# Order of the opening DMA loads on the sync queue in the delta-net chunk phase (`dn_chunks`)

A Trainium2 kernel in raw Bass, reviewed for correctness before it was run.

## The reference

~~~python
import jax, jax.numpy as jnp
from jax import lax
import numpy as np
D_MODEL = 1024
BATCH = 1
SEQ = 1024
DEPTH = 2
N_META = 16
CONV_WIDTH = 4
NORM_EPS = 1e-6
RG_WIDTH = 2 * D_MODEL
RG_BLOCK = 256
RG_BLOCKS = RG_WIDTH // RG_BLOCK
RG_C = 8.0
DN_HEAD_DIM = 128
DN_QK_HEADS = D_MODEL // DN_HEAD_DIM
DN_V_HEADS = 2 * DN_QK_HEADS
DN_QK_WIDTH = DN_QK_HEADS * DN_HEAD_DIM
DN_V_WIDTH = DN_V_HEADS * DN_HEAD_DIM
DN_CONV_CH = 2 * DN_QK_WIDTH + DN_V_WIDTH
DN_PROJ = DN_CONV_CH + DN_V_WIDTH + 4 * DN_V_HEADS
CHUNK = 64
N_A_LAYERS = (DEPTH + 1) // 2
N_B_LAYERS = DEPTH // 2
kernel_name = "hybrid_rglru_gdn_meta_encoder"
def rms_norm(x, w):
    xf = x.astype(jnp.float32)
    y = xf * lax.rsqrt(jnp.mean(xf * xf, axis=-1, keepdims=True) + NORM_EPS)
    return (y * w.astype(jnp.float32)).astype(x.dtype)
def l2_norm(x):
    return x * lax.rsqrt(jnp.sum(x * x, axis=-1, keepdims=True) + NORM_EPS)
def dwconv(x, w):
    k, c = w.shape
    return lax.conv_general_dilated(
        x, w.astype(x.dtype)[:, None, :], window_strides=(1,),
        padding=[((k - 1) // 2, k // 2)],
        dimension_numbers=("NWC", "WIO", "NWC"), feature_group_count=c)
def linear_recurrence(a, b):
    def combine(l, r):
        return l[0] * r[0], r[0] * l[1] + r[1]
    _, h = lax.associative_scan(combine, (a, b), axis=1)
    return h
def rglru_mixer(y, w_in, conv_w, conv_b, gate_w, gate_b, lam, w_out):
    bsz, t, _ = y.shape
    xb, zb = jnp.split(y @ w_in, 2, axis=-1)
    xb = dwconv(xb, conv_w) + conv_b.astype(y.dtype)
    xf = xb.astype(jnp.float32)
    xh = xb.reshape(bsz, t, RG_BLOCKS, RG_BLOCK)
    outs = []
    for d in range(2):
        gates = jnp.einsum("btnc,gncm->gbtnm", xh, gate_w[d].astype(y.dtype)) \
            + gate_b[d][:, None, None].astype(y.dtype)
        r = jax.nn.sigmoid(gates[0].astype(jnp.float32)).reshape(bsz, t, RG_WIDTH)
        i = jax.nn.sigmoid(gates[1].astype(jnp.float32)).reshape(bsz, t, RG_WIDTH)
        log_a = -RG_C * jax.nn.softplus(-lam[d].astype(jnp.float32)) * r
        a = jnp.exp(log_a)
        b = jnp.sqrt(-jnp.expm1(2.0 * log_a)) * (i * xf)
        if d == 1:
            h = jnp.flip(linear_recurrence(jnp.flip(a, 1), jnp.flip(b, 1)), 1)
        else:
            h = linear_recurrence(a, b)
        outs.append(h)
    o = (outs[0] + outs[1]) * jax.nn.silu(zb.astype(jnp.float32))
    return o.astype(y.dtype) @ w_out
def chunk_gated_delta(q, k, v, g, beta):
    c = q.shape[3]
    dv = v.shape[-1]
    incl = jnp.tril(jnp.ones((c, c), dtype=bool))
    strict = jnp.tril(jnp.ones((c, c), dtype=bool), -1)
    gc = jnp.cumsum(g, axis=-1)
    diff = gc[..., :, None] - gc[..., None, :]
    decay = jnp.exp(jnp.where(incl, diff, -jnp.inf))
    kb = k * beta[..., None]
    a_mat = jnp.where(strict, jnp.einsum("bhnid,bhnjd->bhnij", kb, k) * decay, 0.0)
    eye = jnp.eye(c, dtype=q.dtype)
    rhs = jnp.concatenate([v * beta[..., None], kb * jnp.exp(gc)[..., None]], axis=-1)
    sol = lax.linalg.triangular_solve(a_mat + eye, rhs, left_side=True, lower=True,
                                      unit_diagonal=True)
    u, w = sol[..., :dv], sol[..., dv:]
    qk = jnp.einsum("bhnid,bhnjd->bhnij", q, k) * decay
    q_dec = q * jnp.exp(gc)[..., None]
    k_tail = k * jnp.exp(gc[..., -1:] - gc)[..., None]
    g_tot = jnp.exp(gc[..., -1])
    def step(s, inp):
        u_n, w_n, qk_n, qd_n, kt_n, gt_n = inp
        v_new = u_n - jnp.einsum("bhck,bhkv->bhcv", w_n, s)
        o = jnp.einsum("bhck,bhkv->bhcv", qd_n, s) + jnp.einsum("bhcj,bhjv->bhcv", qk_n, v_new)
        s = s * gt_n[..., None, None] + jnp.einsum("bhck,bhcv->bhkv", kt_n, v_new)
        return s, o
    bsz, hh = q.shape[0], q.shape[1]
    s0 = jnp.zeros((bsz, hh, q.shape[-1], dv), q.dtype)
    xs = tuple(jnp.moveaxis(z, 2, 0) for z in (u, w, qk, q_dec, k_tail, g_tot))
    _, o = lax.scan(step, s0, xs)
    return jnp.moveaxis(o, 0, 2)
def delta_direction(q, k, v, g, beta, reverse):
    bsz, t, hh, _ = q.shape
    n_pad = (-t) % CHUNK
    arrs = [q, k, v, g, beta]
    if reverse:
        arrs = [jnp.flip(z, 1) for z in arrs]
    lo, hi = (0, n_pad) if reverse else (n_pad, 0)
    arrs = [jnp.pad(z, [(0, 0), (lo, hi)] + [(0, 0)] * (z.ndim - 2)) for z in arrs]
    tp = t + n_pad
    nc = tp // CHUNK
    qc, kc, vc = [z.reshape(bsz, nc, CHUNK, hh, -1).transpose(0, 3, 1, 2, 4) for z in arrs[:3]]
    gcn, bc = [z.reshape(bsz, nc, CHUNK, hh).transpose(0, 3, 1, 2) for z in arrs[3:]]
    o = chunk_gated_delta(qc, kc, vc, gcn, bc)
    o = o.transpose(0, 2, 3, 1, 4).reshape(bsz, tp, hh, -1)[:, lo:tp - hi]
    return jnp.flip(o, 1) if reverse else o
def deltanet_mixer(y, w_in, conv_w, a_log, dt_bias, norm_w, w_out):
    bsz, t, _ = y.shape
    proj = y @ w_in
    qkv, z, ab = jnp.split(proj, [DN_CONV_CH, DN_CONV_CH + DN_V_WIDTH], axis=-1)
    qkv = jax.nn.silu(dwconv(qkv, conv_w))
    q, k, v = jnp.split(qkv, [DN_QK_WIDTH, 2 * DN_QK_WIDTH], axis=-1)
    rep = DN_V_HEADS // DN_QK_HEADS
    q = l2_norm(q.reshape(bsz, t, DN_QK_HEADS, DN_HEAD_DIM).astype(jnp.float32)) * (DN_HEAD_DIM ** -0.5)
    k = l2_norm(k.reshape(bsz, t, DN_QK_HEADS, DN_HEAD_DIM).astype(jnp.float32))
    q = jnp.repeat(q, rep, axis=2)
    k = jnp.repeat(k, rep, axis=2)
    v = v.reshape(bsz, t, DN_V_HEADS, DN_HEAD_DIM).astype(jnp.float32)
    ab = ab.astype(jnp.float32)
    a_in = ab[..., :2 * DN_V_HEADS].reshape(bsz, t, 2, DN_V_HEADS)
    b_in = ab[..., 2 * DN_V_HEADS:].reshape(bsz, t, 2, DN_V_HEADS)
    g = -jnp.exp(a_log.astype(jnp.float32)) * jax.nn.softplus(a_in + dt_bias.astype(jnp.float32))
    beta = jax.nn.sigmoid(b_in)
    o_f = delta_direction(q, k, v, g[:, :, 0], beta[:, :, 0], reverse=False)
    o_b = delta_direction(q, k, v, g[:, :, 1], beta[:, :, 1], reverse=True)
    o = rms_norm(o_f + o_b, norm_w) * jax.nn.silu(z.reshape(bsz, t, DN_V_HEADS, DN_HEAD_DIM).astype(jnp.float32))
    return o.reshape(bsz, t, DN_V_WIDTH).astype(y.dtype) @ w_out
def setup_inputs(seed: int = 0) -> dict:
    key = jax.random.key(seed)
    ks = jax.random.split(key, 16)
    nrm = jax.random.normal
    f32 = jnp.float32
    a0 = jax.random.uniform(ks[8], (N_A_LAYERS, 2, RG_WIDTH), f32, 0.9, 0.999)
    dt = jax.random.uniform(ks[13], (N_B_LAYERS, 2, DN_V_HEADS), f32, 0.001, 0.1)
    return {
        "x": nrm(ks[0], (BATCH, SEQ, D_MODEL), f32),
        "meta_tokens": nrm(ks[1], (N_META, D_MODEL), f32),
        "norm_w": 1.0 + 0.1 * nrm(ks[2], (DEPTH, 2, D_MODEL), f32),
        "rg_w_in": nrm(ks[3], (N_A_LAYERS, D_MODEL, 2 * RG_WIDTH), f32) * D_MODEL ** -0.5,
        "rg_conv_w": nrm(ks[4], (N_A_LAYERS, CONV_WIDTH, RG_WIDTH), f32) * CONV_WIDTH ** -0.5,
        "rg_conv_b": 0.01 * nrm(ks[5], (N_A_LAYERS, RG_WIDTH), f32),
        "rg_gate_w": nrm(ks[6], (N_A_LAYERS, 2, 2, RG_BLOCKS, RG_BLOCK, RG_BLOCK), f32) * RG_BLOCK ** -0.5,
        "rg_gate_b": 0.1 * nrm(ks[7], (N_A_LAYERS, 2, 2, RG_BLOCKS, RG_BLOCK), f32),
        "rg_lambda": jnp.log(a0) - jnp.log1p(-a0),
        "rg_w_out": nrm(ks[9], (N_A_LAYERS, RG_WIDTH, D_MODEL), f32) * RG_WIDTH ** -0.5,
        "dn_w_in": nrm(ks[10], (N_B_LAYERS, D_MODEL, DN_PROJ), f32) * D_MODEL ** -0.5,
        "dn_conv_w": nrm(ks[11], (N_B_LAYERS, CONV_WIDTH, DN_CONV_CH), f32) * CONV_WIDTH ** -0.5,
        "dn_a_log": jnp.log(jax.random.uniform(ks[12], (N_B_LAYERS, 2, DN_V_HEADS), f32, 1.0, 16.0)),
        "dn_dt_bias": jnp.log(jnp.expm1(dt)),
        "dn_norm_w": 1.0 + 0.1 * nrm(ks[14], (N_B_LAYERS, DN_HEAD_DIM), f32),
        "dn_w_out": nrm(ks[15], (N_B_LAYERS, DN_V_WIDTH, D_MODEL), f32) * DN_V_WIDTH ** -0.5,
    }
def reference(x, meta_tokens, norm_w, rg_w_in, rg_conv_w, rg_conv_b, rg_gate_w, rg_gate_b,
              rg_lambda, rg_w_out, dn_w_in, dn_conv_w, dn_a_log, dn_dt_bias, dn_norm_w, dn_w_out):
    bsz = x.shape[0]
    meta = jnp.broadcast_to(meta_tokens.astype(x.dtype)[None], (bsz, N_META, x.shape[-1]))
    h = jnp.concatenate([meta, x], axis=1)
    for i in range(DEPTH):
        y = rms_norm(h, norm_w[i, 0])
        j = i // 2
        if i % 2 == 0:
            y = rglru_mixer(y, rg_w_in[j], rg_conv_w[j], rg_conv_b[j], rg_gate_w[j],
                            rg_gate_b[j], rg_lambda[j], rg_w_out[j])
        else:
            y = deltanet_mixer(y, dn_w_in[j], dn_conv_w[j], dn_a_log[j], dn_dt_bias[j],
                               dn_norm_w[j], dn_w_out[j])
        h = h + rms_norm(y, norm_w[i, 1])
    return h[:, N_META:]
_drawn_inputs = setup_inputs
def setup_inputs(seed=0):
    import zlib
    import numpy as np
    out = dict(_drawn_inputs(seed))
    spreads = {}
    factors = {}
    for name, (base, spread) in spreads.items():
        noise = np.random.default_rng([zlib.crc32(name.encode()), seed]).standard_normal(out[name].shape)
        drawn = base * np.exp(spread * noise) if base else spread * noise
        out[name] = __import__('jax').numpy.asarray(drawn.astype(out[name].dtype))
    for name, factor in factors.items():
        out[name] = (out[name] * factor).astype(out[name].dtype)
    return out
~~~

## The kernel before

This version passed the check below.

Parts that the change does not touch are left out, as marked.

~~~python
import math
from contextlib import ExitStack
import numpy as np
import concourse.bass as bass
from concourse import mybir
F32 = mybir.dt.float32
F32R = mybir.dt.float32r
ALU = mybir.AluOpType
ACT = mybir.ActivationFunctionType
P = 128
D = 1024
KT = D // P
SEQ, META = 1024, 16
T = SEQ + META
CH = 104
NC = T // CH
PIECES = [(0, 416), (416, 416), (832, 208)]
EVEN = [(0, 348), (348, 346), (694, 346)]
AB_PIECES = [(6, (0, 512)), (7, (512, 512)), (3, (1024, 16))]
CPB = 4
W = 2048
WT = W // P
RG_BLOCKS = 8
QK_HEADS = 8
V_HEADS = 16
EPS = 1e-6
LEVELS = 7
UNIT = KT * P
FIRST_COLUMNS = (W // 2, 0, W, W + P)
A_CONV, A_GATEB = 0, 64
B_NORM, B_CONVB, B_LAM, B_DNNORM = 0, 32, 48, 80
class Phase(ExitStack):
# ... lines 33 to 36 left out
    def semaphore(self, name):
        self.sems.append(self.enter_context(self.nc.semaphore(name)))
        return self.sems[-1]
    @property
    def passed(self):
        if not self._passed:
            self._passed.append(self.semaphore("passed"))
        return self._passed[0]
    def counter(self, name, per=0, start=1, ahead=0, given=0):
        self.counters.append(Sem(self.semaphore(name), per, start, ahead, given))
        return self.counters[-1]
    def block(self):
        if self.counters:
            with self.nc.Block() as block:
                def begin(e, which):
                    for k in self.counters[which::5]:
                        e.sem_inc(k.sem, k.start + k.given)
# ... lines 54 to 78 left out
def build(nc, x, meta_tokens, norm_w, rg_w_in, rg_conv_w, rg_conv_b, rg_gate_w, rg_gate_b, rg_lambda,
          rg_w_out, dn_w_in, dn_conv_w, dn_a_log, dn_dt_bias, dn_norm_w, dn_w_out, out):
    with ExitStack() as top:
        def sb(stack, name, shape, dt=F32, **side):
            return stack.enter_context(nc.sbuf_tensor(name, shape, dt, **side))
# ... lines 84 to 87 left out
        h_dram = nc.dram_tensor("h_scratch", (KT, P, T), F32, kind="Internal").ap()
        o_dram = nc.dram_tensor("o_scratch", (WT, P, T), F32, kind="Internal").ap()
        rows_dram = nc.dram_tensor("rows_scratch", (2, 2 * V_HEADS, T), F32, kind="Internal").ap()
        nq_dram = nc.dram_tensor("nq_scratch", (QK_HEADS, NC, CH, 8 * CH), F32, kind="Internal").ap()
        qk_dram = nc.dram_tensor("qk_scratch", (2 * QK_HEADS, P, T), F32, kind="Internal").ap()
        z_dram = nc.dram_tensor("z_scratch", (V_HEADS, P, T), F32, kind="Internal").ap()
        krow_dram = nc.dram_tensor("krow_scratch", (QK_HEADS, CH, NC * P), F32, kind="Internal").ap()
        vrow_dram = nc.dram_tensor("vrow_scratch", (QK_HEADS, CH, NC * 2 * P), F32, kind="Internal").ap()
        ps = top.enter_context(nc.psum_tensor("ps", [P, 8, 512], F32))
# ... lines 97 to 157 left out
def setup(nc, sb, ps, c, x, meta_tokens, norm_w, rg_conv_w, rg_conv_b, rg_gate_b, rg_lambda,
          dn_conv_w, dn_norm_w, ht):
    with Phase(nc) as s:
        prow = sb(s, "prow", [P, 3, P])
        ROWS = 4
# ... lines 163 to 165 left out
        sem = lambda n: s.semaphore(n)
# ... lines 167 to 328 left out
def norms(nc, sb, ps, c, tag, h_dram, yt, ysum, post, pre, yhi, ylo, out=None, h=None, ab=None, first=None,
          lead=None):
    par = c["par"]
    with Phase(nc) as s:
        ht = sb(s, tag + "_h", [P, KT, T]) if h is None else h
        sq = sb(s, tag + "_sq", [P, 2, T])
        RN, TMP = (1, 3) if lead else (2, 4)
        rn = sb(s, tag + "_rn", [P, RN, T])
        tmp = sb(s, tag + "_tmp", [P, TMP, T]) if pre is not None else None
        ROWS = 4
        orow = sb(s, tag + "_orow", [CH, ROWS, D]) if out is not None else None
        groups = ((0, NC),) if out is None else ((0, NC // 2), (NC // 2, NC))
        sem = lambda n: s.semaphore(tag + n)
# ... lines 342 to 496 left out
class Weights:
    def __init__(self, nc, sb, s, tag, parts, act_units=0, ahead=0, room=None, come=0, given=None):
# ... lines 499 to 506 left out
        self.split = s.counter(tag + "_w_split", per, 2, ahead, given)
    def load(self, e, n, j, *pairs, gone=0):
        e.wait_ge(self.split.sem, self.split.at(n, j - 1 - gone))
        hold(e, self.passed)
# ... lines 511 to 553 left out
def rg_loop(nc, sb, ps, c, yhi, ylo, room, w_in, gate_w, o_dram, w_out, y, ysum, twin, o_raw):
    with Phase(nc) as s:
# ... lines 556 to 567 left out
        S = lambda name, per=0, start=1: s.counter("rg_" + name, per, start)
# ... lines 569 to 580 left out
        o_in = [s.semaphore(f"rgo_o_in{k}") for k in range(WT - 2)]
        hi_done, lo_dve, lo_pool = (s.semaphore("rgo_" + name) for name in ("ohi", "olo_dve", "olo_pool"))
# ... lines 583 to 587 left out
        LAST = RG_BLOCKS - 1
        OPU = 4
        BY_POOL = range(5, 11)
        BY_DVE = [0, 1, 2, 3, 4, 11, 12, 13, 14, 15]
        DT = [(d, t) for d in (1, 0) for t in range(2)]
        X0, X1, G0, G1, Z0, Z1 = range(6)
        @block.sync
        def _(e):
# ... lines 596 to 618 left out
            def out_columns(n, j):
                wo.load(e, n, j, (lambda r: r.rearrange("p (k m) -> p k m", k=OPU),
                                  out_cols[:, j, :, bass.ds(n * 2 * P, 2 * P)]))
            def load(*ks):
                for k in ks:
                    e.dma_start(o_src[k], o_dram[k]).then_inc(o_in[k], 16)
# ... lines 625 to 889 left out
        def _(e):
            def taps_in(n):
                e.wait_ge(taps.sem, taps.at(n, 0))
                taps_of = par[:, 0, A_CONV:A_CONV + 64].rearrange("p (j t) -> p j t", t=WT)
                e.tensor_copy(dpar[:, :, :], taps_of[:, 1:4, bass.ds(n * 2, 2)]).then_inc(dpar_done.sem, 1)
                e.wait_ge(dpar_done.sem, dpar_done.at(n, 1))
            def convolve(n, t, these=(1, 2, 3)):
# ... lines 897 to 967 left out
def dn_project(nc, sb, ps, c, t, yhi, ylo, room, w_in, row_consts, rows_dram, qk_dram, krow_dram, vrow_dram, z_dram,
               nq_dram):
    AB, HD = 4 * V_HEADS, 2 * V_HEADS
    with Phase(nc) as s:
# ... lines 972 to 977 left out
        RING = 5
# ... lines 979 to 998 left out
        sem = lambda n: s.semaphore("ab_" + n)
# ... lines 1000 to 1004 left out
        S = lambda name, per=0, start=1: s.counter("dp_" + name, per, start)
# ... lines 1006 to 1021 left out
        OFF = (*FIRST_COLUMNS, 2 * W, 2 * W + P)
        MUL = (P, P, 2 * P, 2 * P, 2 * P, 2 * P)
# ... lines 1024 to 1027 left out
        def _(e):
            cols = w_in[0].rearrange("(k p) m -> p k m", p=P)
            gc_rows = rows_dram[1].rearrange("(d h) t -> d h t", d=2)
            def load(n, j):
                wt.load(e, n, j, (lambda r: r.rearrange("p (k m) -> p k m", k=KT),
                                  cols[:, :, bass.ds(n * MUL[j] + OFF[j], P)]))
# ... lines 1034 to 1041 left out
            def store_qk(n, i):
                e.wait_ge(normed.sem, normed.at(n, i + 1))
                hold(e, s.passed)
                e.dma_start(qk_dram.rearrange("a p t -> p a t")[:, bass.ds(n * 2 + i, 1), :],
                            qk[:, i:i + 1, :]).then_inc(qk_out[i].sem, 16)
            def store_rows(n, dram, rows, groups, done):
                e.wait_ge(row_done.sem, row_done.at(n, groups))
                hold(e, s.passed)
                e.dma_start(dram.rearrange("n c x -> c n x")[:, bass.ds(n, 1), :], rows).then_inc(done.sem, 16)
            def store_z(n, i):
                e.wait_ge(z_out.sem, z_out.at(n, 2 * i + 2))
                hold(e, s.passed)
                e.dma_start(z_dram.rearrange("a p t -> p a t")[:, bass.ds(n * 2 + i, 1), :],
                            zs[:, i:i + 1, :]).then_inc(z_st[i].sem, 16)
            def store_nq(n, *chunks):
                for k in chunks:
# ... lines 1058 to 1068 left out
            def turn(n, last, first=False):
                ahead = (lambda j: None) if last else (lambda j: load(n + 1, j))
                if not first:
                    load_decays(n)
                load(n, 4), load(n, 5)
                if first:
                    store_tables()
# ... lines 1076 to 1079 left out
                store_qk(n, 1)
                store_rows(n, krow_dram, krow.rearrange("c k m -> c (k m)").unsqueeze(1), 3, krow_out)
                store_nq(n, 0, 1)
                ahead(2)
# ... lines 1084 to 1086 left out
                ahead(3)
                store_rows(n, vrow_dram, vrow.rearrange("c k r m -> c (k r m)").unsqueeze(1), 8, vrow_out)
                store_nq(n, 6, 7, 8, 9)
                store_z(n, 1)
# ... lines 1091 to 1100 left out
        def _(e):
# ... lines 1102 to 1105 left out
            def turn(n, last):
                def strengths(*chunks):
                    for k in chunks:
                        e.wait_ge(nb_done.sem, nb_done.at(n, k + 1))
                        for d in range(2):
                            v = nq[k % RING][:, d, 0]
                            ins = e.tensor_tensor(v, v, bcol[:, d, step_of(k, d), :].unsqueeze(2)
                                                  .to_broadcast([CH, 2, CH]), ALU.mult)
                        ins.then_inc(nt_done.sem, 1)
# ... lines 1115 to 1126 left out
        def _(e):
# ... lines 1128 to 1148 left out
            def keys_by_tokens(n, q):
# ... lines 1150 to 1154 left out
                for i in range(min(4, NC - 4 * q)):
                    ins = e.transpose(ps[0:CH, 6 + q % 2, i * P:(i + 1) * P], qk[:, 0, cs(4 * q + i)],
                                      c["ident"][:, :])
                ins.then_inc(turned.sem, 1)
# ... lines 1159 to 1168 left out
            def products(n, k):
# ... lines 1170 to 1172 left out
                else:
                    e.wait_ge(raw_done.sem, raw_done.at(n, k - 1))
                e.matmul(ps[0:CH, 7 - k % 2, 0:2 * CH], qk[:, 0, cs(k)], qk[:, :, cs(k)], start=True, stop=True) \
                    .then_inc(gram.sem, 1)
            def strengths_by_tokens():
# ... lines 1178 to 1266 left out
        def _(e):
            e.wait_ge(pad_done.sem, pad_done.at(0, 1))
            def turn(n, first=False):
# ... lines 1270 to 1288 left out
                def square(i):
                    e.wait_ge(silu.sem, silu.at(n, i + 1))
                    if i == 0:
                        e.wait_ge(gm_done.sem, gm_done.at(n, 0))
                        e.wait_ge(picked.sem, picked.at(n, 0))
                    e.activation(sq[:, i, :], qk[:, i, :], ACT.Square, scale=0.5).then_inc(sq_done.sem, 1)
                def logs(i):
                    e.wait_ge(normed.sem, normed.at(n, i - 1))
# ... lines 1297 to 1312 left out
                def z(i):
                    e.wait_ge(tile.sem, tile.at(n, i + 5))
                    e.wait_ge(z_st[i].sem, z_st[i].at(n, 0))
                    for src, dst in even_parts(ps, 3 * i, zs[:, i, :]):
                        e.activation(dst, src, ACT.Tanh, scale=0.5).then_inc(z_tanh.sem, 1)
                def keys_out(q):
# ... lines 1319 to 1321 left out
                    k0, k1 = 4 * q, min(4 * q + 4, NC)
                    e.activation(krow[:, k0:k1, :].rearrange("p a m -> p (a m)"),
                                 ps[0:CH, 6 + q % 2, 0:(k1 - k0) * P], ACT.Copy).then_inc(row_done.sem, 1)
                def values_out(q):
                    e.wait_ge(turned.sem, turned.at(n, q + 4))
                    if q == 0:
                        e.wait_ge(vrow_out.sem, vrow_out.at(n, 0))
                    e.activation(vrow[:, 2 * q:2 * q + 2, :, :].rearrange("p a b m -> p (a b m)"),
                                 ps[0:CH, q % 3, :], ACT.Copy, scale=0.25).then_inc(row_done.sem, 1)
                def products_out(*chunks):
# ... lines 1332 to 1406 left out
        def _(e):
            conv_w = par[:, 2, :].rearrange("p (j t) -> p j t", t=32)
            def columns(n):
                e.wait_ge(nt_done.sem, nt_done.at(n, 0))
                e.tensor_copy(gcol[:, :, :, :], t["gc"][:, :, :, bass.ds(n * 2, 2)]).then_inc(cols_done.sem, 1)
                e.tensor_copy(bcol[:, :, :, :], t["beta"][:, :, :, bass.ds(n * 2, 2)]).then_inc(cols_done.sem, 1)
            def swaps():
                first = c["level_mask"][:, 0, :, 0:CH]
# ... lines 1415 to 1422 left out
            def inputs():
                e.wait_ge(consts_in, 32)
                e.wait_ge(ab_t, 1)
                for k0, k1 in ((0, 8), (8, NC)):
                    src = ps[0:CH, 6 + k0 // 8, 0:(k1 - k0) * AB].rearrange("p (k m) -> p k m", m=AB)
                    e.tensor_tensor(xa[:, k0:k1, :], src[:, :, 0:HD],
                                    consts[:, 0, :].unsqueeze(1).to_broadcast([CH, k1 - k0, HD]), ALU.add) \
                        .then_inc(dve, 1)
            def strengths():
# ... lines 1432 to 1435 left out
                for dd in range(2):
                    ea = consts[:, 2, dd * V_HEADS:(dd + 1) * V_HEADS].unsqueeze(1).to_broadcast([CH, NC, V_HEADS])
                    e.scalar_tensor_tensor(g_tok[:, dd, :, :], turned_d(spv, dd), -1.0, ea, ALU.mult, ALU.mult) \
                        .then_inc(dve, 1)
# ... lines 1440 to 1455 left out
            def turn(n, first=False):
                e.tensor_copy(dpar[:, :, 0:1], conv_w[:, :, bass.ds(n + 8, 1)]).then_inc(dpar_done.sem, 1)
                e.tensor_copy(dpar[:, :, 1:2], conv_w[:, :, bass.ds(n, 1)]).then_inc(dpar_done.sem, 1)
                e.tensor_copy(dpar[:, :, 2:4], conv_w[:, :, bass.ds(n * 2 + 16, 2)]).then_inc(dpar_done.sem, 1)
                if not first:
                    columns(n)
# ... lines 1462 to 1470 left out
                def norm(i):
                    e.wait_ge(rn_done.sem, rn_done.at(n, i + 1))
                    e.tensor_tensor(qk[:, i, :], qk[:, i, :], rn[:, i, :], ALU.mult).then_inc(normed.sem, 1)
                def z(i):
                    e.wait_ge(z_tanh.sem, z_tanh.at(n, 2 * i + 2))
                    for src, dst in even_parts(ps, 3 * i, zs[:, i, :]):
                        e.scalar_tensor_tensor(dst, dst, 1.0, src, ALU.add, ALU.mult).then_inc(z_out.sem, 1)
                def differences(*chunks):
# ... lines 1479 to 1487 left out
                def systems(*chunks):
                    for k in chunks:
# ... lines 1490 to 1493 left out
                        if k >= 2:
                            e.wait_ge(qkt_done.sem, qkt_done.at(n, k - 1))
                        e.tensor_tensor(gm[:, b], raw[:, k].unsqueeze(1).to_broadcast([CH, 2, 2, CH]),
                                        c["gram_mask"][:, :, :, :], ALU.mult).then_inc(gm_done.sem, 1)
                        e.wait_ge(gm_done.sem, gm_done.at(n, k + 1))
                        e.wait_ge(e_done.sem, e_done.at(n, k + 1))
                        e.wait_ge(nq_out[k % RING].sem, nq_out[k % RING].at(n, 16 * (k // RING)))
                        for q, done in enumerate((nb_done, qkt_done)):
                            e.tensor_tensor(nq[k % RING][:, :, q],
                                            gm[:, b, :, q, :].unsqueeze(2).to_broadcast([CH, 2, 2, CH]),
                                            ex[:, k], ALU.mult).then_inc(done.sem, 1)
                def pairs():
                    e.tensor_tensor(near, raw[:, :, 0, :], t["swap"].unsqueeze(1).to_broadcast([CH, NC, CH]),
                                    ALU.mult).then_inc(picked.sem, 1)
                    e.wait_ge(picked.sem, picked.at(n, 1))
                    e.tensor_reduce(next_to, near, mybir.AxisListType.X, ALU.add).then_inc(picked.sem, 1)
                    e.wait_ge(picked.sem, picked.at(n, 2))
                    for d in range(2):
                        order = slice(None) if d == 0 else slice(None, None, -1)
                        v = t["pair"][:, d, :, bass.ds(n * 2, 2)]
                        e.tensor_tensor(v, v, next_to[:, order].unsqueeze(2).to_broadcast([CH, NC, 2]), ALU.mult) \
                            .then_inc(picked.sem, 1)
                if first:
# ... lines 1517 to 1548 left out
def dn_chunks(nc, sb, ps, c, tabs, qk_dram, krow_dram, vrow_dram, z_dram, nq_dram, rows_dram, o_dram,
              w_out, placed, base, y, ysum, asq):
    PAIRS = NC // 2
    TURNS = QK_HEADS // 2
    STEPS = 2 * NC
    SLOTS = LEVELS + 2
    YS, ZS = LEVELS + 1, LEVELS + 1
    PIECES_AT = {0: (0, 0), 2: (0, 1), 3: (0, 2), 4: (0, 3), 5: (1, 0), 6: (1, 1), 7: (1, 2), 8: (1, 3)}
    LN_AT, EXP_AT, SCALE_AT, GATE_AT = [3, 4, 5, 6, 8], [2, 3, 4, 5, 7], [3, 4, 5, 6, 8], [4, 5, 6, 7, 8]
    m4 = 4 * CH
    with Phase(nc) as s:
# ... lines 1560 to 1563 left out
        head = {k: sb(s, "head_" + k, [P if k == "gt" else CH, 2, 2, NC, 2])
                for k in ("eg", "tail", "gt", "beta", "pair")}
        krow = sb(s, "krow", [CH, 2, NC, P])
        v_at = (nc.sbuf_base + 31) // 32 * 32
        vrow = sb(s, "vrow", [CH, 2, NC, 2, P])
        nhr = sb(s, "nhr", [CH, 4, 4, CH], F32R)
        uu, zz = sb(s, "uu", [CH, 2, 4, CH], F32R), sb(s, "zz", [CH, 2, 4, CH], F32R)
        pp = sb(s, "pp", [CH, 2, 2, 4, CH], F32R)
        twos = sb(s, "twos", [CH, 2, 4 * CH + 2], F32R)
        q_at = (nc.sbuf_base + 31) // 32 * 32
        qk = sb(s, "c_qk", [P, 2, 2, T])
        z_at = (nc.sbuf_base + 31) // 32 * 32
        zs = sb(s, "c_zs", [P, 2, 2, T])
        o_at = (nc.sbuf_base + 31) // 32 * 32
        vo = sb(s, "c_vo", [P, 2, 2, T])
# ... lines 1579 to 1581 left out
        LAST, OPU = TURNS - 1, 4
        K, V, Q, Z, O, N = ([at + 4 * T * i for i in range(n)] for at, n in (
            (base + 4 * T * (KT + 2), 2), (v_at, 10), (q_at, 4), (z_at, 4), (o_at, 4), (n_at, 8)))
        assert K[1] + 4 * T <= v_at and V[9] + 4 * T <= q_at
        EARLY, MIDDLE = (0, 1, 2, 3), (4, 5)
        ORDER = (0, 1, 12, 13, 2, 3, 4, 5, 6, 7, 8, 9, 10, 11, 14, 15)
# ... lines 1588 to 1594 left out
        S = lambda name, per=0, start=1: s.counter("dn_" + name, per, start)
        each = lambda name, k=1: S(name, k * STEPS)
        eye_done, heads = S("eye"), S("heads", 12)
        qk_in, krow_in, vrow_in, z_in = ([S(f"{name}_in{i}", 16, 16) for i in (0, 1)]
                                         for name in ("qk", "krow", "vrow", "z"))
        c_in = [S(f"c_in{i}", 16 * STEPS, 16) for i in (0, 1)]
        nq_in, nt_done = [S(f"nq_in{i}", 64, 16) for i in range(NC)], each("nt", 2)
# ... lines 1602 to 1608 left out
        o_in = [s.semaphore(f"dno_o_in{k}") for k in range(12)]
        hi_done, lo_done = s.semaphore("dno_ohi"), s.semaphore("dno_olo")
# ... lines 1611 to 1619 left out
        def nth(g, i, k):
            return g // 2 * 2 * k + 2 * i + g % 2 + 1
        def inner(g, first):
            return g // NC * (NC - 1) + g % NC + (0 if first else 1)
        def late(g):
            return g // NC * PAIRS + g % NC - PAIRS + 1
        def both(g, v):
            a, b = chunk(g, 0), chunk(g, 1)
            return v[:, a:b + 1:b - a] if a < b else v[:, a:(b - 1 if b else None):b - a]
        def period(p, steps, pre, inverse, state, finish, final, extra=lambda *_: None):
            lo, hi = steps
            for l in range(SLOTS):
                for g in (2 * p, 2 * p + 1):
                    if lo <= g < hi:
                        inverse(g, l + 1)
                for g in (2 * p + 2, 2 * p + 3):
                    if lo <= g < hi:
                        pre(g, l)
                if l in PIECES_AT:
                    g = 2 * p - 2 + PIECES_AT[l][0]
                    if lo <= g < hi:
                        state(g, PIECES_AT[l][1])
                g = {6: 2 * p - 2, 1: 2 * p - 3}.get(l)
                if g is not None and lo <= g < hi and g % NC >= PAIRS:
                    finish(g)
                if p >= 6 and p % PAIRS in (1, 2):
                    final((p - 6) // PAIRS, SLOTS * (p % PAIRS - 1) + l)
                extra(p, l)
        def turn(n, last, tables, *parts, extra=lambda *_: None):
            for p in range(3, 2 * PAIRS + 3):
                if p % PAIRS == 3 and not (last and p > PAIRS):
                    tables(p // PAIRS + 1)
                period(p, (0, STEPS if last else STEPS + 8), *parts, extra=extra)
        def program(e, tables, make, extra):
            parts = make(0)
            tables(0, 0)
            for p in (-1, 0, 1, 2):
                period(p, (0, 2 * p + 4), *parts)
            with e.Fori(0, TURNS - 1) as n:
                turn(n, False, lambda h: tables(n, h), *make(n))
            turn(LAST, True, lambda h: tables(LAST, h), *make(LAST), extra=extra)
        nothing = lambda *_: None
        @block.sync
        def _(e):
            rows = rows_dram[0].rearrange("(d h) t -> d h t", d=2)
            def load(n, h):
                i = h % 2
                if h >= 2:
                    e.wait_ge(om.sem, om.at(n, (h - 2) * NC + NC))
                    e.wait_ge(kt_done.sem, kt_done.at(n, (h - 2) * NC + NC))
                    e.wait_ge(gated.sem, gated.at(n, (h - 2) * 5 + 5))
                hold(e, s.passed)
                e.dma_start(qk[:, i], qk_dram.rearrange("a p t -> p a t")[:, bass.ds(n * 4 + 2 * h, 2), :]) \
                    .then_inc(qk_in[i].sem, 16)
                e.dma_start(krow[:, i].rearrange("c k m -> c (k m)").unsqueeze(1),
                            krow_dram.rearrange("n c x -> c n x")[:, bass.ds(n * 2 + h, 1), :]) \
                    .then_inc(krow_in[i].sem, 16)
                e.dma_start(vrow[:, i].rearrange("c k r m -> c (k r m)").unsqueeze(1),
                            vrow_dram.rearrange("n c x -> c n x")[:, bass.ds(n * 2 + h, 1), :]) \
                    .then_inc(vrow_in[i].sem, 16)
                e.dma_start(zs[:, i], z_dram.rearrange("a p t -> p a t")[:, bass.ds(n * 4 + 2 * h, 2), :]) \
                    .then_inc(z_in[i].sem, 16)
            def store(n, h):
                e.wait_ge(gated.sem, gated.at(n, 5 * h + 5))
                hold(e, s.passed)
                e.dma_start(o_dram.rearrange("a p t -> p a t")[:, bass.ds(n * 4 + 2 * h, 2), :], vo[:, h]) \
                    .then_inc(o_out[h].sem, 16)
            def load_systems(n, g):
                if g >= NC:
                    e.wait_ge(om.sem, om.at(n, g - NC + 1))
                hold(e, s.passed)
                for d in range(2):
                    src = nq_dram.rearrange("n k c (d x) -> c n k d x", d=2)
                    e.dma_start(nq[:, g % NC, d].rearrange("c q r i -> c (q r i)").unsqueeze(1),
                                src[:, bass.ds(n * 2 + g // NC, 1), chunk(g, d), d, :]).then_inc(nq_in[g % NC].sem, 16)
            def decay_rows(n, g):
                b = g % 2
                if g >= 2:
                    e.wait_ge(om.sem, om.at(n, g - 1))
                hold(e, s.passed)
                for d in range(2):
                    src = rows[d][bass.ds(n * 4 + g // NC * 2, 2), cs(g, d)]
                    e.dma_start(qd[:, b, 2 * d:2 * d + 2, :], src.partition_broadcast(P)) \
                        .then_inc(c_in[b].sem, 16)
            out_cols = w_out[0].rearrange("(u k p) m -> p u k m", p=P, k=OPU)
            def out_columns(n, j):
                wo.load(e, n, j, (lambda r: r.rearrange("p (k m) -> p k m", k=OPU),
                                  out_cols[:, j, :, bass.ds(n * 2 * P, 2 * P)]))
            def out_rows(*ks):
                for k in ks:
                    e.dma_start(o_src[k], o_dram[k]).then_inc(o_in[k], 16)
            def turn(n, last):
                for p in range(3, 2 * PAIRS + 3):
                    if p == 8 and not last:
                        store(n, 0)
                        load(n, 2)
                    if p == 7 and last:
                        out_columns(0, 0), out_columns(0, 1)
                        for i in range(2):
                            e.wait_ge(o_out[i].sem, o_out[i].at(LAST, 0))
                        e.wait_ge(om.sem, om.at(LAST, NC))
                        e.wait_ge(kt_done.sem, kt_done.at(LAST, NC))
                        out_rows(0, 1)
                    for g in (2 * p + 4, 2 * p + 5):
                        if not last or g < STEPS:
                            load_systems(n, g)
                    for g in (2 * p, 2 * p + 1):
                        if not last or g < STEPS:
                            decay_rows(n, g)
                    if p == 8 and last:
                        e.wait_ge(om.sem, om.at(LAST, NC + PAIRS))
                        out_rows(2, 3)
                if not last:
                    store(n, 1)
                    load(n, 3)
            for g in (0, 1):
                load_systems(0, g)
            load(0, 0)
            for g in range(2, NC):
                load_systems(0, g)
            for g in range(6):
                decay_rows(0, g)
                if g == 1:
                    load(0, 1)
            with e.Fori(0, TURNS - 1) as n:
                turn(n, False)
            turn(LAST, True)
            e.wait_ge(tb_done.sem, tb_done.at(LAST, STEPS))
            out_rows(4, 5)
            e.wait_ge(om.sem, om.at(LAST, STEPS))
            e.wait_ge(kt_done.sem, kt_done.at(LAST, STEPS))
            out_rows(6, 7)
            out_columns(0, 2)
            out_rows(8, 9, 10, 11)
            out_columns(0, 3)
            with e.Fori(1, KT // 2) as n:
                for j in range(4):
                    out_columns(n, j)
        @block.gpsimd
        def _(e):
            eye = c["ident"][0:CH, 0:CH].unsqueeze(1).to_broadcast([CH, 4, CH])
            for b in range(2):
                e.tensor_copy(twos[:, b, 0:m4].rearrange("p (m i) -> p m i", m=4), eye).then_inc(eye_done.sem, 1)
            def make(n):
                def pre(g, l):
                    if l != 2 + 2 * (g % 2):
                        return
                    v, eyes = nq[:, g % NC, :, 0], c["ident"][0:CH, 0:CH].unsqueeze(1).unsqueeze(1)
                    eyes = eyes.to_broadcast([CH, 2, 2, CH])
                    e.wait_ge(nq_in[g % NC].sem, nq_in[g % NC].at(n, 32 * (g // NC + 1)))
                    if g >= 4:
                        e.wait_ge(zm.sem, zm.at(n, nth(g - 4, 0, ZS)))
                    e.tensor_tensor(D4(nhr[:, g % 4, :, :]), v, eyes, ALU.add).then_inc(nt_done.sem, 1)
                    e.wait_ge(nt_done.sem, nt_done.at(n, 2 * g + 1))
                    e.tensor_tensor(v, v, eyes, ALU.subtract).then_inc(nt_done.sem, 1)
                def inverse(g, l):
                    if l != LEVELS:
                        return
                    b = g % 2
                    e.wait_ge(zev.sem, zev.at(n, nth(g, LEVELS - 1, LEVELS)))
                    if g >= 2:
                        e.wait_ge(tb_done.sem, tb_done.at(n, g - 1))
                    e.tensor_tensor(uu[:, b, :, :], zz[:, b, :, :].bitcast(F32), eye, ALU.add) \
                        .then_inc(u_done.sem, 1)
                def state(g, piece):
                    if piece != 0:
                        return
                    b, i = g % 2, par_of(g)
                    e.wait_ge(c_in[b].sem, c_in[b].at(n, 32 * (g // 2 + 1)))
                    if g % NC == 0:
                        e.wait_ge(qk_in[i].sem, qk_in[i].at(n, 16 * (g // STEPS + 1)))
                        e.wait_ge(krow_in[i].sem, krow_in[i].at(n, 16 * (g // STEPS + 1)))
                    for d in range(2):
                        ins = e.tensor_tensor(qd[:, b, 2 * d:2 * d + 2, :], qd[:, b, 2 * d:2 * d + 2, :],
                                              qk[:, i, 1, cs(g, d)].unsqueeze(1).to_broadcast([P, 2, CH]),
                                              ALU.mult)
                    ins.then_inc(qd_done.sem, 1)
                    if g >= 2 and (g - 2) % NC != NC - 1:
                        e.wait_ge(sm.sem, sm.at(n, inner(g - 2, False)))
                    for d in range(2):
                        ins = e.tensor_tensor(kt[:, b, 2 * d:2 * d + 2, :],
                                              krow[:, i, chunk(g, d), :].unsqueeze(1).to_broadcast([CH, 2, P]),
                                              head["tail"][:, i, d, g % NC, :].unsqueeze(2).to_broadcast([CH, 2, P]),
                                              ALU.mult)
                    ins.then_inc(kt_done.sem, 1)
                def final(h, l):
# ... lines 1806 to 1809 left out
                    e.wait_ge(scaled.sem, scaled.at(n, 5 * h + q + 1))
                    e.wait_ge(z_in[h].sem, z_in[h].at(n, 16))
                    e.tensor_tensor(vo[:, h, :, v], vo[:, h, :, v], zs[:, h, :, v], ALU.mult).then_inc(gated.sem, 1)
                return pre, inverse, state, nothing, final
            def weights(p, l):
# ... lines 1815 to 1823 left out
        def _(e):
            e.wait_ge(eye_done.sem, eye_done.at(0, 2))
            MS = (3, 2, 1, 0)
            def widened(bank, m, lhs, rhs):
                if m == 0:
                    return e.matmul(ps[0:CH, bank, 0:CH], lhs, rhs, start=True, stop=True)
                o = ps[0:CH, bank, (m - 1) * CH:(m + 1) * CH].rearrange("p (a i) -> p a i", a=2)
                return e.matmul(o, lhs, rhs.unsqueeze(1).to_broadcast([CH, 2, CH]), start=True, stop=True)
            def make(n):
                def inverse(g, l):
# ... lines 1834 to 1870 left out
                def state(g, piece):
                    b, i = g % 2, par_of(g)
                    first, final = g % NC == 0, g % NC == NC - 1
                    if piece == 0:
                        if first:
                            return
                        if g % NC == 1:
                            e.wait_ge(qk_in[i].sem, qk_in[i].at(n, 16 * (g // STEPS + 1)))
                        e.wait_ge(snew.sem, snew.at(n, inner(g - 1, False)))
                        e.wait_ge(oacc.sem, oacc.at(n, g))
                        for d in range(2):
                            ins = e.matmul(ps[0:CH, 6, d * 2 * P:(d + 1) * 2 * P], qk[:, i, 0, cs(g, d)],
                                           st[:, b, 2 * d:2 * d + 2, :], start=True, stop=True)
                        ins.then_inc(ksm.sem, 1)
                    elif piece == 1:
                        if first:
                            e.wait_ge(vrow_in[i].sem, vrow_in[i].at(n, 16 * (g // STEPS + 1)))
                            if g:
                                e.wait_ge(vn_done.sem, vn_done.at(n, g))
# ... lines 1890 to 1892 left out
                        for m in range(4):
                            rhs = vrow[:, i, chunk(g, m // 2), m % 2, :] if first else rr[:, m, :]
                            ins = e.matmul(ps[0:CH, 7, m * P:(m + 1) * P], tb[:, b, m, :], rhs,
                                           start=True, stop=True)
# ... lines 1897 to 1928 left out
            def first_rows(p, l):
                if p != 2 * PAIRS or l not in (0, 2, 4, 8):
                    return
                k = (0, 2, 4, 8).index(l)
# ... lines 1933 to 1970 left out
        def _(e):
# ... lines 1972 to 2024 left out
            HIGH_AT = {(8, 1): (0,), (8, 3): (1,), (8, 5): (12,), (8, 7): (13,), (9, 1): (2,), (9, 3): (3,),
# ... lines 2026 to 2032 left out
            with e.Fori(0, KT // 2) as n:
                row = lambda t: y[:, bass.ds(n * 2 + t, 1), :].rearrange("p a t -> p (a t)")
                for t in range(2):
                    if t == 0:
# ... lines 2037 to 2048 left out
        def _(e):
            def tables(n, h):
# ... lines 2051 to 2054 left out
                for d in range(2):
                    e.tensor_scalar(head["pair"][:, i, d], tabs["pair"][:, d, :, bass.ds(n * 4 + 2 * h, 2)],
                                    tabs["alone"][:, d:d + 1], None, ALU.add).then_inc(heads.sem, 1)
                for name in ("tail", "gt", "beta", "eg"):
                    src = tabs[name][:, :, :, bass.ds(n * 4 + 2 * h, 2)]
                    if name == "eg":
                        ins = e.tensor_scalar(head[name][:, i], src, -0.5, None, ALU.mult)
# ... lines 2062 to 2064 left out
            def make(n):
                def pre(g, l):
# ... lines 2067 to 2075 left out
                    e.tensor_tensor(twos[:, b, :].rearrange("p (d x) -> p d x", d=2)[:, :, 0:2 * CH]
                                    .rearrange("p d (r i s) -> p d r i s", r=2, s=2)[:, :, :, :, 0],
                                    c["level_mask"][:, 0, 0, 0:CH:2].unsqueeze(1).unsqueeze(1)
                                    .to_broadcast([CH, 2, 2, CH // 2]),
                                    head["pair"][:, par_of(g), :, g % NC, :].unsqueeze(3)
                                    .to_broadcast([CH, 2, 2, CH // 2]), ALU.mult).then_inc(twos_done.sem, 1)
                def inverse(g, l):
                    b = g % 2
                    Y4 = ps[0:CH, 2 * b, 0:m4].rearrange("p (m i) -> p m i", m=4)
                    eye = c["ident"][0:CH, 0:CH].unsqueeze(1).to_broadcast([CH, 4, CH])
                    if l <= LEVELS + 1:
                        e.wait_ge(ym.sem, ym.at(n, nth(g, l - 1, YS)))
                    if l < LEVELS:
                        e.tensor_tensor(D4(pp[:, b, l % 2, :, :]), D4(Y4),
                                        c["level_mask"][:, l, :, 0:CH].unsqueeze(2).to_broadcast([CH, 2, 2, CH]),
                                        ALU.mult).then_inc(yev.sem, 1)
                    elif l == LEVELS:
# ... lines 2093 to 2102 left out
                def state(g, piece):
                    b, i, k = g % 2, par_of(g), g % NC
                    if piece == 0 and k:
                        e.wait_ge(ksm.sem, ksm.at(n, inner(g, True)))
                        e.wait_ge(vm.sem, vm.at(n, g))
                        for m in range(4):
                            d, r = m // 2, m % 2
                            ins = e.scalar_tensor_tensor(rr[:, m, :], ps[0:CH, 6, m * P:(m + 1) * P],
                                                         head["eg"][:, i, d, k, r:r + 1],
                                                         vrow[:, i, chunk(g, d), r, :], ALU.mult, ALU.add)
                        ins.then_inc(r_done.sem, 1)
                    elif piece == 2:
# ... lines 2115 to 2145 left out
            LOW_AT = {(8, 2): (0,), (8, 4): (1,), (8, 6): (12,), (8, 8): (13,), (9, 2): (2,), (9, 4): (3,),
# ... lines 2147 to 2160 left out
_OUT = (1, SEQ, D)
_INS = ["x", "meta_tokens", "norm_w", "rg_w_in", "rg_conv_w", "rg_conv_b", "rg_gate_w", "rg_gate_b",
        "rg_lambda", "rg_w_out", "dn_w_in", "dn_conv_w", "dn_a_log", "dn_dt_bias", "dn_norm_w", "dn_w_out"]
def kernel(**inputs):
# ... lines 2165 to 2168 left out
    for name in _INS:
        a = np.ascontiguousarray(inputs[name])
        arrays[f"in_{name}"] = a
        args.append(nc.dram_tensor(f"in_{name}", a.shape, mybir.dt.from_np(a.dtype), kind="ExternalInput").ap())
    args.append(nc.dram_tensor("out_0", _OUT, F32, kind="ExternalOutput").ap())
# ... lines 2174 to 2177 left out
~~~

## The change

The chunk phase opens with a long run of DMAs on the sync queue, and the first steps need only a few of them. `load` gains a selector so that `qk`, `krow`, `vrow` and `z` can be issued separately. The opening is rewritten so that systems, values and decay rows are issued in the order in which the first steps consume them. The gate input `z` and the second head's tensors, which are needed much later, go to the end, so compute can start sooner.

~~~diff
--- before.py
+++ after.py
@@ -1661,25 +1661,30 @@
         nothing = lambda *_: None
         @block.sync
         def _(e):
             rows = rows_dram[0].rearrange("(d h) t -> d h t", d=2)
-            def load(n, h):
+            def load(n, h, *which):
                 i = h % 2
                 if h >= 2:
                     e.wait_ge(om.sem, om.at(n, (h - 2) * NC + NC))
                     e.wait_ge(kt_done.sem, kt_done.at(n, (h - 2) * NC + NC))
                     e.wait_ge(gated.sem, gated.at(n, (h - 2) * 5 + 5))
                 hold(e, s.passed)
-                e.dma_start(qk[:, i], qk_dram.rearrange("a p t -> p a t")[:, bass.ds(n * 4 + 2 * h, 2), :]) \
-                    .then_inc(qk_in[i].sem, 16)
-                e.dma_start(krow[:, i].rearrange("c k m -> c (k m)").unsqueeze(1),
-                            krow_dram.rearrange("n c x -> c n x")[:, bass.ds(n * 2 + h, 1), :]) \
-                    .then_inc(krow_in[i].sem, 16)
-                e.dma_start(vrow[:, i].rearrange("c k r m -> c (k r m)").unsqueeze(1),
-                            vrow_dram.rearrange("n c x -> c n x")[:, bass.ds(n * 2 + h, 1), :]) \
-                    .then_inc(vrow_in[i].sem, 16)
-                e.dma_start(zs[:, i], z_dram.rearrange("a p t -> p a t")[:, bass.ds(n * 4 + 2 * h, 2), :]) \
-                    .then_inc(z_in[i].sem, 16)
+                which = which or ("qk", "krow", "vrow", "z")
+                if "qk" in which:
+                    e.dma_start(qk[:, i], qk_dram.rearrange("a p t -> p a t")[:, bass.ds(n * 4 + 2 * h, 2), :]) \
+                        .then_inc(qk_in[i].sem, 16)
+                if "krow" in which:
+                    e.dma_start(krow[:, i].rearrange("c k m -> c (k m)").unsqueeze(1),
+                                krow_dram.rearrange("n c x -> c n x")[:, bass.ds(n * 2 + h, 1), :]) \
+                        .then_inc(krow_in[i].sem, 16)
+                if "vrow" in which:
+                    e.dma_start(vrow[:, i].rearrange("c k r m -> c (k r m)").unsqueeze(1),
+                                vrow_dram.rearrange("n c x -> c n x")[:, bass.ds(n * 2 + h, 1), :]) \
+                        .then_inc(vrow_in[i].sem, 16)
+                if "z" in which:
+                    e.dma_start(zs[:, i], z_dram.rearrange("a p t -> p a t")[:, bass.ds(n * 4 + 2 * h, 2), :]) \
+                        .then_inc(z_in[i].sem, 16)
             def store(n, h):
                 e.wait_ge(gated.sem, gated.at(n, 5 * h + 5))
                 hold(e, s.passed)
                 e.dma_start(o_dram.rearrange("a p t -> p a t")[:, bass.ds(n * 4 + 2 * h, 2), :], vo[:, h]) \
@@ -1731,17 +1736,20 @@
                         out_rows(2, 3)
                 if not last:
                     store(n, 1)
                     load(n, 3)
-            for g in (0, 1):
+            load_systems(0, 0), load_systems(0, 1)
+            load(0, 0, "vrow")
+            decay_rows(0, 0), decay_rows(0, 1)
+            load(0, 0, "qk", "krow")
+            load_systems(0, 2), load_systems(0, 3)
+            decay_rows(0, 2), decay_rows(0, 3)
+            load_systems(0, 4), load_systems(0, 5)
+            decay_rows(0, 4), decay_rows(0, 5)
+            for g in range(6, NC):
                 load_systems(0, g)
-            load(0, 0)
-            for g in range(2, NC):
-                load_systems(0, g)
-            for g in range(6):
-                decay_rows(0, g)
-                if g == 1:
-                    load(0, 1)
+            load(0, 0, "z")
+            load(0, 1)
             with e.Fori(0, TURNS - 1) as n:
                 turn(n, False)
             turn(LAST, True)
             e.wait_ge(tb_done.sem, tb_done.at(LAST, STEPS))
~~~

## The check

The check is the build for the chip, then a run in the instruction-level simulator with its race detector on. The run must end, and the outputs must be finite and agree with the reference within bounds. The ways it can end:

A. it passes
B. a data race: two accesses to the same memory (SBUF, PSUM or DRAM) that nothing orders, a PSUM bank conflict among them
C. a semaphore race: a wait that different increments can meet, or an increment or clear that is not ordered with a wait and can change what the wait sees
D. deadlock or hang: instructions wait on each other for ever, whether the build finds the cycle, the simulator stops, or the run times out
E. NaN or inf turns up in an output or on the way
F. wrong values: finite, but they differ from the reference by more than the check allows
G. a read of memory that was never written or still holds another tile's data, or an access out of bounds
H. the build refuses the kernel: no space, an operand or instruction that the hardware rules do not allow, or a check of the builder such as low-precision accumulation
I. the chip stops the program with an error

## The review, before the run

The change moves DMAs on one in-order queue. Bytes, destinations and increments stay the same, so the risk lies in the waits that now stand in front of loads they used to follow.

**Contents and counts.** The opening still issues `load_systems` 0 to 9, `decay_rows` 0 to 5, all four parts of `load(0, 0)`, and `load(0, 1)`, each once. The empty selector falls back to all four parts, so `load(n, 2)` and `load(n, 3)` are unchanged. `qk_in`, `krow_in`, `vrow_in`, `z_in`, `c_in` and `nq_in` reach the same totals. Safe.

**Buffers.** For `h < 2`, `load` has no reuse wait, and its targets are fresh in this phase. `decay_rows(0, 0)` and `decay_rows(0, 1)` fill the two `qd` buffers for the first time, also without a wait. Later rows keep `om.at(n, g - 1)`. No new overlap, out-of-range index or unwritten read appears.

**Waits on the sync queue.** `decay_rows` has `if g >= 2: e.wait_ge(om.sem, om.at(n, g - 1))`. Row set 2 therefore waits for one `om` increment (step 0), and row set 3 for two (steps 0 and 1). The reuse waits `om.at(n, g - NC + 1)` and `om.at(LAST, STEPS)` show one increment per step. Before the change, all ten systems stood ahead of these waits. Now `load_systems(0, 4), load_systems(0, 5)` comes after `decay_rows(0, 2), decay_rows(0, 3)`.

**What step 1 needs.** In `program`, period `p = 1` runs with bounds (0, 6). In each slot it calls `inverse` for 2 and 3, then `pre` for 4 and 5, then, in every slot but l = 1, a `state` piece. On GpSimd the relevant order is:

- l = 0: `state(0, 0)`, which needs `c_in[0]`, `qk_in[0]` and `krow_in[0]`, all issued by then.
- l = 2: `pre(4)`, from `if l != 2 + 2 * (g % 2)`. It waits on `nq_in[4]` for both directions (32).
- l = 4: `pre(5)`, which waits on `nq_in[5]`.
- l = 5: `state(1, 0)`, from `PIECES_AT[5] = (1, 0)`. It writes `qd` and `kt` for step 1.

**The cycle.**
- Sync at `decay_rows(0, 3)` waits for `om` of step 1.
- That output matmul reads `qd[:, 1]`, which GpSimd multiplies in place in `state(1, 0)`. The matmul's code is elided. However, `om` is the only guard on refilling `qd`, so in the passing version it must follow that write.
- GpSimd cannot reach `state(1, 0)`, because it stands at `pre(4)` waiting for `nq_in[4]`.
- The DMA that raises `nq_in[4]` is behind sync's wait.

An engine's stream is in order, so no party can move. If `om` of step 0 arrives, sync passes `decay_rows(0, 2)` and sticks on the next call. If some elided code makes step 0 wait too, it sticks one call earlier.

**Same pattern again.** `decay_rows(0, 4)` and `decay_rows(0, 5)` wait for steps 2 and 3, which run in period 2. There `pre(6)` at l = 2 and `pre(7)` at l = 4 precede `state(3, 0)` at l = 5. Systems 6 and 7 are issued only afterwards. Moving systems 4 and 5 alone would not be enough.

**Comparison with the loop.** In `turn`, period p issues systems 2p+4 and 2p+5 before decay rows 2p and 2p+1. By that rule systems 6 and 7 belong before decay rows 2 and 3. The new opening breaks that lead; the old one kept it.

**Late `z` and second head.** `z_in` is first needed in `final` at p = 7, and the second head's tensors from step 10. Both would be in time if the queue reached them.

**Numerics.** No arithmetic changed.

**Least trusted place.** `decay_rows(0, 2), decay_rows(0, 3)` standing before `load_systems(0, 4), load_systems(0, 5)`.

A 3%, B 1%, C 1%, D 93%, E 0.5%, F 0.5%, G 0.5%, H 0.3%, I 0.2%.

Forecast: D.

## The result

The version deadlocked.

~~~text
DeadlockException: Deadlock detected!
simulate(): machine quiescent with 22 timeline(s) still parked — deadlock:
  core 0 I-14481: parked on SemWait { wait: SyncWait { sync_type: semaphore, id: 173, ant_name: Some("dn_om"), wait_mode: sem_ge_imm, wait_value: Some(3), wait_reg: None }, receive_overhead_ns: 8 }
  core 0 I-14483: parked on DeviceAcquire { device: Engine { engine: Activation, component: WAIT_STAGE }, role: OTHER, parts: DeviceParts { mask: 65535, mode: 0 } }
  core 0 I-15977: parked on SemWait { wait: SyncWait { sync_type: semaphore, id: 169, ant_name: Some("dn_sm"), wait_mode: sem_ge_imm, wait_value: Some(3), wait_reg: None }, receive_overhead_ns: 11 }
  core 0 I-6803: parked on SemWait { wait: SyncWait { sync_type: semaphore, id: 173, ant_name: Some("dn_om"), wait_mode: sem_ge_imm, wait_value: Some(3), wait_reg: None }, receive_overhead_ns: 0 }
  core 0 I-7661: parked on SemWait { wait: SyncWait { sync_type: semaphore, id: 191, ant_name: Some("dn_nq_in4"), wait_mode: sem_ge_imm, wait_value: Some(48), wait_reg: None }, receive_overhead_ns: 8 }
  core 0 I-8948: parked on DeviceAcquire { device: Engine { engine: PE, component: WAIT_STAGE }, role: OTHER, parts: DeviceParts { mask: 65535, mode: 0 } }
  core 0 I-8948: parked on SemWait { wait: SyncWait { sync_type: semaphore, id: 176, ant_name: Some("dn_kt"), wait_mode: sem_ge_imm, wait_value: Some(3), wait_reg: None }, receive_overhead_ns: 29 }
  core 0 I-8949: parked on DeviceAcquire { device: Engine { engine: PE, component: WAIT_STAGE }, role: OTHER, parts: DeviceParts { mask: 65535, mode: 0 } }
  core 0 I-8950: parked on DeviceAcquire { device: Engine { engine: PE, component: WAIT_STAGE }, role: OTHER, parts: DeviceParts { mask: 65535, mode: 0 } }
  core 0 I-8951: parked on DeviceAcquire { device: Engine { engine: PE, component: WAIT_STAGE }, role: OTHER, parts: DeviceParts { mask: 65535, mode: 0 } }
  core 0 I-8953: parked on DeviceAcquire { device: Engine { engine: PE, component: WAIT_STAGE }, role: OTHER, parts: DeviceParts { mask: 65535, mode: 0 } }
  Core 0: PE waits for PL, PL waits for SP, SP waits for PE.
  The program has branches, so an instruction said to be still to come may never run.
  Core 0: PE is stuck at I-8948 (Matmult, kernel.py:1912): dn_kt (Sem176) is 2 and must be >= 3. PL I-7674 (TensorTensor, kernel.py:1808) would add 1, but comes 9 instructions after I-7661, where PL is stuck; 38 more instructions would add to it.
[cut]
~~~

## The repair

A later version passed the same check. Against the failing version:

~~~diff
--- before.py
+++ after.py
@@ -1735,26 +1735,24 @@
                         e.wait_ge(om.sem, om.at(LAST, NC + PAIRS))
                         out_rows(2, 3)
                 if not last:
                     store(n, 1)
                     load(n, 3)
             load_systems(0, 0), load_systems(0, 1)
             load(0, 0, "vrow")
             decay_rows(0, 0), decay_rows(0, 1)
             load(0, 0, "qk", "krow")
-            load_systems(0, 2), load_systems(0, 3)
+            for g in range(2, NC):
+                load_systems(0, g)
             decay_rows(0, 2), decay_rows(0, 3)
-            load_systems(0, 4), load_systems(0, 5)
-            decay_rows(0, 4), decay_rows(0, 5)
-            for g in range(6, NC):
-                load_systems(0, g)
             load(0, 0, "z")
             load(0, 1)
+            decay_rows(0, 4), decay_rows(0, 5)
             with e.Fori(0, TURNS - 1) as n:
                 turn(n, False)
             turn(LAST, True)
             e.wait_ge(tb_done.sem, tb_done.at(LAST, STEPS))
             out_rows(4, 5)
             e.wait_ge(om.sem, om.at(LAST, STEPS))
             e.wait_ge(kt_done.sem, kt_done.at(LAST, STEPS))
             out_rows(6, 7)
             out_columns(0, 2)
~~~

## Why

The fault is one of order on the sync queue. These lines of the change cause it:

- `load_systems(0, 2), load_systems(0, 3)`
- `decay_rows(0, 2), decay_rows(0, 3)`
- `load_systems(0, 4), load_systems(0, 5)`

`decay_rows` holds a wait, `if g >= 2: e.wait_ge(om.sem, om.at(n, g - 1))`. Row set 3 therefore waits for two `om` increments, those of steps 0 and 1.

Three places in code order make the ring:

- **Sync (SP).** The wait in `decay_rows(0, 3)` comes first, and the DMAs of `load_systems(0, 4)` come after it.
- **GpSimd (PL).** In period 1, `pre(4)` comes at l = 2. `state(1, 0)` comes at l = 5, from `PIECES_AT` 5: (1, 0).
- **TensorE (PE).** A matmul that waits for step 1's `kt` comes first. The `om` increment of step 1 must still lie ahead of PE, since the tool says SP waits for PE.

So sync waits for PE to signal `om` of step 1. PE waits for GpSimd to write step 1's `kt`. GpSimd waits in `pre(4)` for system 4, whose DMAs sync has not issued.

The printed values fit, taking `at` as start plus count:

- `dn_om` must reach 3, which is start 1 plus two steps.
- `dn_nq_in4` must reach 48, which is start 16 plus 32 for two directions.
- `dn_kt` "is 2 and must be >= 3": start 1 plus step 0 is there, and step 1 is missing.

The instruction that would raise `dn_kt` is given at kernel.py:1808. With the eight lines the change adds above it, that is the `kt` `tensor_tensor` in GpSimd's `state`. The tool puts it behind I-7661, where PL is stuck. Its summary closes the ring: "PE waits for PL, PL waits for SP, SP waits for PE."

Sync passed `decay_rows(0, 2)`, which needs only step 0, if I-6803 is sync's parked wait. Its engine is not printed.

The repair's lines that remove the fault are `for g in range(2, NC): load_systems(0, g)` placed before `decay_rows(0, 2), decay_rows(0, 3)`. For g < NC, `load_systems` has no `om` wait, so all ten systems go out before the first `om` wait. System 4 and 5 then reach `pre` without help from step 1.

The same loop also puts systems 6 and 7 ahead of `decay_rows(0, 4), decay_rows(0, 5)`. Those rows wait for steps 2 and 3. In period 2, `pre(6)` and `pre(7)` stand before `state(3, 0)` on GpSimd, so a second ring of the same kind waited there. No run reached it.

This cures the fault: the dependency is gone, no wait was dropped or weakened, and the later version passed.

Putting `load(0, 0, "z")` and `load(0, 1)` before `decay_rows(0, 4), decay_rows(0, 5)` does not bear on this deadlock. It issues those loads sooner. By the lines shown, steps 2 and 3 need neither, so the other order should also end (not run).

The evidence does not settle which matmul carries `om`, since PE's code there is left out. It also does not show whether that matmul waits for `qd_done` as well or only stands behind the `kt` wait. The report is cut, so not all 22 parked entries are seen.

## On a chip

It would very likely hang on a chip too: the three engines wait in order on semaphores that are to be raised by one another's later instructions or by DMAs not yet issued, and nothing in the ring depends on timing. The Trainium skill's "Debugging Trainium Hangs" lists an unsatisfiable set of semaphore waits as a cause of hangs, which end in an execute timeout; no chip run is shown.

## The review in hindsight

The forecast was right. The deciding step was to set `pre(4)` at l = 2 against `state(1, 0)` at l = 5 on GpSimd, and then to see that "The DMA that raises `nq_in[4]` is behind sync's wait." The report shows the wait on `dn_nq_in4` and the `dn_om` value that `decay_rows(0, 3)` asks for.

One link was drawn through another buffer than the one reported. The review tied step 1's output to `qd[:, 1]`, while the tool found PE stuck on `dn_kt`. Both are written in the same GpSimd call, `state(1, 0)`, so the ring is the same. The review took `qd` by inference because PE's code there is left out, and it said so.

Its warning that "Moving systems 4 and 5 alone would not be enough" agrees with the repair, which moves systems 4 to 9 forward, but no run tested that half-measure.

## What to carry to other kernels

When DMAs on one in-order queue are rearranged, mark each call that contains a wait on compute progress. For each one, list every load that the awaited step needs, on every engine, including loads for later steps that an engine waits for earlier in its own stream.

A software pipeline prefetches ahead, so a step can depend on data several steps beyond it: here step 1 could not finish without system 4. Compare the new prologue with the lead that the steady loop keeps, and issue the wait-free loads on which an awaited step depends before the wait for that step.
